# A change to a kernel

A Trainium2 kernel in raw Bass. Each change is traced through the code before it is run; then its result is given, and at the end why.

## The inputs

From the reference program:

~~~python
D_MODEL = 1024
BATCH = 1
SEQ = 512
DEPTH = 1
DEC_BATCH = 8
DEC_SEQ = 1
PAST_LEN = 2048
PAGE_SIZE = 128
D_MIX = 2 * D_MODEL
D_ATTN = D_MIX // 2
D_SSM = D_MIX - D_ATTN
MLA_HEADS = 8
QK_NOPE = 128
QK_ROPE = 64
V_HEAD = D_ATTN // MLA_HEADS
Q_RANK = 384
KV_RANK = 256
ROPE_THETA = 10000.0
SOFTMAX_SCALE = (QK_NOPE + QK_ROPE) ** -0.5
SSD_HEADDIM = 64
SSD_HEADS = D_SSM // SSD_HEADDIM
SSD_GROUPS = 2
HEADS_PER_GROUP = SSD_HEADS // SSD_GROUPS
D_STATE = 128
CONV_W = 4
CONV_DIM = D_SSM + 2 * SSD_GROUPS * D_STATE
CHUNK = 128
Q_BLOCK = 128
EPS = 1e-6
NEG_BIG = -1e30
SPLIT_POINTS = (Q_RANK,
                Q_RANK + KV_RANK,
                Q_RANK + KV_RANK + QK_ROPE,
                Q_RANK + KV_RANK + QK_ROPE + D_ATTN,
                Q_RANK + KV_RANK + QK_ROPE + D_ATTN + D_SSM,
                Q_RANK + KV_RANK + QK_ROPE + D_ATTN + D_SSM + CONV_DIM)
D_IN_PROJ = SPLIT_POINTS[-1] + SSD_HEADS
kernel_name = 'hymba_mla_ssd_decode_step'
~~~

The reference program's inputs, by name, type and shape:

~~~text
x_prompt: float32 [1, 512, 1024]
x_sample: float32 [8, 1, 1024]
cache_ckv: float32 [1, 160, 128, 256]
cache_krope: float32 [1, 160, 128, 64]
state_conv: float32 [1, 8, 3, 1536]
state_ssm: float32 [1, 8, 16, 64, 128]
page_table: int32 [8, 16]
norm_pre: float32 [1, 1024]
w_in: float32 [1, 1024, 4304]
q_a_norm: float32 [1, 384]
w_q_b: float32 [1, 384, 1536]
kv_a_norm: float32 [1, 256]
w_uk: float32 [1, 256, 8, 128]
w_uv: float32 [1, 256, 8, 128]
conv_w: float32 [1, 4, 1536]
conv_b: float32 [1, 1536]
dt_bias: float32 [1, 16]
a_log: float32 [1, 16]
d_skip: float32 [1, 16]
ssm_norm: float32 [1, 1024]
w_out: float32 [1, 2048, 1024]
norm_post: float32 [1, 1024]
~~~

## The kernel

This version passes the check below. Parts that the changes do not touch are left out, as marked.

~~~python
import concourse.bass as bass
from concourse import mybir
from contextlib import ExitStack
F = mybir.dt.float32
R = mybir.dt.float32r
I32 = mybir.dt.int32
ALU = mybir.AluOpType
ACT = mybir.ActivationFunctionType
AX = mybir.AxisListType
P = 128
D = 1024
NT, NB = 512, 8
TT = NT + NB
HALF = TT // 2
KD = D // P
H, NOPE, ROPE, VH = 8, 128, 64, 128
QR, KVR = 384, 256
SH, HD, GR, NS = 16, 64, 2, 128
CH, NCH = 128, 4
XT = 12
PAST, PAGE = 2048, 128
NPAGE = PAST // PAGE
PHYS = 160
SCALE = (NOPE + ROPE) ** -0.5
EPS = 1e-6
NEG = -1e30
TILES = ([("qa", k) for k in range(3)] + [("c", k) for k in range(2)] + [("kd", 0)]
         + [("z", k) for k in range(4)] + [("x", k) for k in range(XT)] + [("z", k) for k in range(4, 16)])
ITEMS = ([("in", j) for j in range(10)] + [("qb", j) for j in range(6)] + [("in", j) for j in range(10, 34)]
         + [("out", m, k) for m in range(8) for k in range(2)])
NIN = 40
UNIT0, _u = [], 0
for _it in ITEMS:
    UNIT0.append(_u)
    _u += {"in": 2, "qb": 4, "out": 0 if _it[-1] == 0 else 2}[_it[0]]
UNIT0.append(_u)
NIN_UNITS = UNIT0[NIN]
PPS = 4
SPG = NPAGE // PPS
NSTEP = 2 * SPG
SLOT = [divmod(16 * 19 + 3 + 44 * n, 16) for n in range(NSTEP)]
TSLOT = [divmod(16 * 19 + 3 + 44 * n + 12, 16) for n in range(NSTEP)]
VSLOT = [divmod(16 * 19 + 3 + 44 * n + 18, 16) for n in range(NSTEP)]
C_PRE, C_QA, C_KV, C_CW, C_CB, C_D, C_SN, C_PN = 0, 8, 11, 13, 61, 73, 81, 89
NCOL = 97
M_ID, M_ONE, M_TRI, M_MQ, M_ML = range(5)
T_E0, T_E1, T_RQ, T_RK = range(4)
NORM_TILES = [8, 3, 2, 4, 4, 8]
NORM_WIDTH = [D, QR, KVR, 512, 512, D]
SQ0 = [sum(NORM_TILES[:i]) for i in range(7)]
SUMS = [7, 2, 1, 0, 0, 6]
SUM0 = [sum(SUMS[:i]) for i in range(7)]
INV0 = [0, 2, 4, 6, 7, 8]
SHARE = 6
TOT0 = [0, 2, 4, 6, 7, 9]
SAMPLE_SSD = [[0], [1], [2], [3], [4], [5, 6], [7], []]
(X_KR, X_DT, X_AC, X_ACT, X_CK, X_RQ, X_QL, X_SELF) = (1, 2, 3, 4, 5, 6, 10, 11)
ZT = {}
XI = {}
# ... lines 60 to 62 left out
TB = TT * 4
A_, B_, C_, D_, K_ = 0, 16 * TB, 32 * TB, 44 * TB, 56 * TB
F_ = K_ + 4 * TB
G_ = F_ + 24576
H_ = G_ + 36864
def build(nc, a):
    ctx = ExitStack()
    BASE = (nc.sbuf_base + 63) // 64 * 64
    def at(name, shape, dt, off):
        return nc.alloc_sbuf_tensor_at(name, shape, dt, offset=BASE + off).ap()
    def sem(name):
        return ctx.enter_context(nc.semaphore(name))
# ... lines 75 to 99 left out
    qn_lo = at("qn_lo", [P, 3, TT], R, C_ + 9 * TB)
    outp = at("outp", [P, 8, TT], F, C_)
    xraw = at("xraw", [P, KD, TT], F, D_)
    q = at("q", [P, XT, TT], F, D_)
    xres = at("xres", [P, KD, TT], F, D_)
    ckv = at("ckv", [P, 2, TT], F, K_)
    krz = [at("krz0", [P, TT], F, K_ + 2 * TB), at("krz1", [P, TT], F, K_ + 3 * TB)]
    w_raw = [at(f"w_raw{s}", [P, 1024], F, F_ + 4096 * s) for s in range(2)]
    w_hi = [at(f"w_hi{s}", [P, 1024], R, F_ + 8192 + 4096 * s) for s in range(2)]
    w_lo = [at(f"w_lo{s}", [P, 1024], R, F_ + 16384 + 4096 * s) for s in range(2)]
    bcs = at("bcs", [P, 4, NB, NS], F, F_)
    hring = at("hring", [P, 2, 8, NS], F, F_ + 16384)
    kpage = at("kpage", [P, 4, PPS, 320], F, G_)
    vpage = at("vpage", [P, 4, PPS, 256], F, G_ + 20480)
    dec = at("dec", [P, 6, NT], F, G_)
    cbt = at("cbt", [P, GR, NT], F, G_ + 12288)
    btok = at("btok", [P, NCH, GR, NS], F, G_ + 16384)
    st = at("st", [P, NCH, D], F, G_ + 20480)
    stS = at("stS", [P, XT, 3, NB], F, H_ + 5 * TB)
    cvs = at("cvs", [P, 2, XT, NB], F, H_ + 5 * TB + 1152)
    v = at("v", [P, NCH, H * VH], F, G_)
    kn = at("kn", [P, 2, NT], F, G_ + 16384)
    pr = at("pr", [P, 2, 1280], F, G_ + 20480)
    pt = at("pt", [P, 1280], F, G_ + 30720)
    r_pre = at("r_pre", [P, TT], F, H_)
    u = [at("u0", [P, TT], F, H_ + TB), at("u1", [P, TT], F, H_ + 2 * TB)]
    sq = [at("sq0", [P, TT], F, H_ + 3 * TB), at("sq1", [P, TT], F, H_ + 4 * TB)]
    xdte = [at("xdte0", [P, 512], F, H_ + 3 * TB), at("xdte1", [P, 512], F, H_ + 4 * TB)]
    sqs = at("sqs", [P, TT], F, H_ + 5 * TB)
    psm = at("psm", [P, PPS * P], F, H_ + 3 * TB)
    ptb = at("ptb", [P, PPS * P], F, H_ + 4 * TB)
    o_lat = at("o_lat", [P, KVR], F, H_ + 5 * TB)
    o = H_ + 6 * TB
    small = {}
    for name, shape in (("cm", [P, 5, P]), ("cols", [P, NCOL]), ("rows", [P, 2, SH]), ("qlp", [P, 2, NB, 32]),
                        ("qrl", [P, NB, 32]), ("qru", [P, NB, 32]), ("ckbc", [P, 2, KVR]), ("olT", [P, 2, 2, P]),
                        ("xlast", [P, XT, 11]), ("dtt", [P, 80]), ("nacum", [P, 64]), ("toend", [P, 64]),
                        ("ealast", [P, 64]), ("nmh", [P, 2, SPG + 1]), ("alpha", [P, NSTEP]), ("rs", [P, NSTEP]), ("lsum", [P, 2]), ("epsc", [P, 1]), ("nmx", [P, 8]),
                        ("rsum", [P, 8])):
        n = 4
# ... lines 140 to 157 left out
    ckbc, olT, xlast, dtt, nacum, toend, ealast = (small[k] for k in ("ckbc", "olT", "xlast", "dtt", "nacum", "toend", "ealast"))
    nmh, alpha, rs, lsum, epsc, nmx, rsum = (small[k] for k in ("nmh", "alpha", "rs", "lsum", "epsc", "nmx", "rsum"))
    def col(c):
        return cols[:, c:c + 1]
    pm = ctx.enter_context(nc.psum_tensor("pm", [P, 4, 512], F))
    px = ctx.enter_context(nc.psum_tensor("px", [P, 4, 512], F))
    ac_dram = nc.dram_tensor("ac_dram", [NCH, SH, CH], F, kind="Internal").ap()
    ds_dram = nc.dram_tensor("ds_dram", [2, SH, NB], F, kind="Internal").ap()
    bc_dram = nc.dram_tensor("bc_dram", [4 * NB, NS], F, kind="Internal").ap()
    s_const = sem("const_loaded")
    s_x = [sem(f"x_loaded{k}") for k in range(4)]
    s_wl = [sem(f"w_loaded{s}") for s in range(2)]
    s_uk = sem("w_ukT_loaded")
    s_pt = sem("page_table_loaded")
    s_kl, s_vl = sem("page_keys_loaded"), sem("page_values_loaded")
    s_out = sem("stored")
    s_acd, s_dsd, s_bcd = sem("acum_in_dram"), sem("dts_in_dram"), sem("bc_in_dram")
    s_ea, s_dx, s_bcs, s_sts = sem("ea_loaded"), sem("dx_loaded"), sem("bcs_loaded"), sem("conv_state_loaded")
    s_ssm, s_xr, s_cv = sem("final_state_stored"), sem("x_reloaded"), sem("conv_tail_stored")
    s_acb = [sem(f"acb_loaded{s}") for s in range(6)]
    s_hl = [sem(f"state_loaded{s}") for s in range(2)]
    s_hst = [sem(f"state_stored{s}") for s in range(2)]
    s_kv = [sem(f"w_uv_loaded{s}") for s in range(2)]
    a_xhi, a_whi, a_sq, a_rt = sem("xw_hi_done"), sem("w_hi_done"), sem("squares_done"), sem("roots_done")
    a_qhi, a_dt, a_silu, a_tap = sem("qn_hi_done"), sem("dt_exp_done"), sem("silu_done"), sem("conv_tap_done")
    a_prob, a_ptb, a_zs = sem("sample_prob_done"), sem("ptb_copied"), sem("z_silu_done")
    a_cvs, a_bct, a_cp, a_dx = sem("conv_sample_silu"), sem("bc_t_copied"), sem("b_cb_copied"), sem("dx_exp_done")
    a_ea, a_dec, a_h, a_mhi = sem("ea_done"), sem("decay_done"), sem("state_decayed"), sem("mix_hi_done")
# ... lines 186 to 207 left out
    halves = [slice(0, HALF), slice(HALF, TT)]
    def steps(i, r=None):
        return [n for n, (item, k) in enumerate(SLOT) if item == i and r in (None, k // 8)]
    def sums(i, r=None):
        return [n for n, (item, k) in enumerate(VSLOT) if item == i and r in (None, k // 8)]
    def quarters_of(h):
        todo = [(b, t) for b in (SAMPLE_SSD[h] if h < H else []) for t in range(8)]
        n = len(todo) // 4
        return [todo[n * k:n * k + n] for k in range(4)]
    def poff(qb):
        return P * qb * (qb + 1) // 2
    def toff(kb):
        return 512 * kb - P * kb * (kb - 1) // 2
    block = ctx.enter_context(nc.Block())
    @block.sync
    def _(sp):
        def load_item(i):
            it, s = ITEMS[i], i % 2
            if i >= 2:
                sp.wait_ge(v_wlo, i - 1)
            if it[0] == "in":
                sp.dma_start(w_raw[s], a["w_in"][it[1]]).then_inc(s_wl[s], 16)
            elif it[0] == "qb":
                sp.dma_start(w_raw[s][:, 0:768], a["w_qb"][it[1]]).then_inc(s_wl[s], 16)
            else:
                sp.dma_start(w_raw[s], a["w_out"][it[1], it[2]]).then_inc(s_wl[s], 16)
        def load_pages(what, n):
            g, p0 = n // SPG, PPS * (n % SPG)
            to, of, done, free = ((kpage, "cache_k", s_kl, p_sc), (vpage, "cache_v", s_vl, p_pn))[what]
            if n:
                sp.wait_ge(free, n)
            for j in range(4):
                for p in range(PPS):
                    at_ = (4 * g + j) * NPAGE + p0 + p
                    index = sp.value_load(ptab[0:1, at_:at_ + 1])
                    sp.dma_start(to[:, j, p, :], a[of][bass.ds(index, 1)].rearrange("a p n -> p (a n)")).then_inc(done, 16)
        sp.dma_start(cols, a["cols"]).then_inc(s_cols, 16)
        for k in range(4):
            sp.dma_start(xraw[:, 2 * k:2 * k + 2, :], a["xT"][:, 2 * k:2 * k + 2, :]).then_inc(s_x[k], 16)
            if k == 0:
                load_item(0)
        sp.dma_start(cm, a["cm"]).then_inc(s_const, 16)
        load_item(1)
        sp.dma_start(rows, a["rows"]).then_inc(s_rows, 16)
        sp.dma_start(rot, a["rot"]).then_inc(s_rot, 16)
        sp.dma_start(cosT, a["cosT"]).then_inc(s_rot, 16)
        sp.dma_start(sinT, a["sinT"]).then_inc(s_rot, 16)
        sp.dma_start(sel, a["sel"]).then_inc(s_rot, 16)
        sp.dma_start(ptab, a["ptab"]).then_inc(s_pt, 16)
        for i in range(NIN):
            if i + 2 < NIN:
                load_item(i + 2)
            if i == 4:
                sp.dma_start(w_ukT, a["w_ukT"]).then_inc(s_uk, 16)
            if i == 15:
                sp.wait_ge(v_dt, 5)
                sp.dma_start(ac_dram.rearrange("c h l -> (c h) l"), acT).then_inc(s_acd, 16)
                sp.dma_start(ds_dram.rearrange("k h b -> (k h) b"), dsT).then_inc(s_dsd, 16)
                sp.wait_ge(s_pt, 16)
            if i in (16, 17):
                load_pages(i - 16, 0)
            for n in steps(i - 1):
                if n + 1 < NSTEP:
                    load_pages(0, n + 1)
            for n in sums(i - 1):
                if n + 1 < NSTEP:
                    load_pages(1, n + 1)
        sp.wait_ge(p_pv, 2)
        sp.dma_start(stS, a["conv_state"]).then_inc(s_sts, 16)
        sp.dma_start(a["o_tail"], a["conv_tail"]).then_inc(s_cv, 16)
        sp.wait_ge(v_ck, 2)
        sp.dma_start(a["o_ckv"], ckv).then_inc(s_out, 16)
        sp.wait_ge(v_aux, X_CK)
        sp.dma_start(a["o_kr"], krz[0][0:ROPE, :]).then_inc(s_out, 16)
        sp.wait_ge(g_last, XT)
        sp.dma_start(a["o_xlast"], xlast).then_inc(s_out, 16)
        sp.wait_ge(p_acc, NIN_UNITS)
        sp.wait_ge(s_acd, 16)
        sp.wait_ge(s_dsd, 16)
        def load_dxs():
            for k in range(2):
                for hh in range(2):
                    sp.dma_start(dxs[64 * hh:64 * hh + 64, k, :, :],
                                 ds_dram[k].rearrange("(t u) b -> u t b", u=2)[hh].partition_broadcast(64)).then_inc(s_dx, 16)
        def load_state(b):
            if b >= 2:
                sp.wait_ge(s_hst[b % 2], 16 * (b // 2))
                sp.wait_ge(v_dot, 8 * (b - 1))
            sp.dma_start(hring[:, b % 2], a["ssm_state"][b]).then_inc(s_hl[b % 2], 16)
        def store_state(b):
            sp.wait_ge(g_h, 8 * b + 8)
            sp.dma_start(a["o_ssms"][b], hring[:, b % 2]).then_inc(s_hst[b % 2], 16)
        def load_acb(h):
            if h >= 6:
                sp.wait_ge(p_y, (h - 6) // 2 + 1)
            sp.dma_start(dec[:, h % 6, :].rearrange("p (c l) -> p c l", c=NCH),
                         ac_dram[:, h, :].partition_broadcast(P)).then_inc(s_acb[h % 6], 16)
# ... lines 305 to 350 left out
    def _(act):
        def hi(i):
            s, n = i % 2, 768 if ITEMS[i][0] == "qb" else 1024
            act.wait_ge(s_wl[s], 16 * (i // 2 + 1))
            if i >= 2 and ITEMS[i - 2][0] == "out" and ITEMS[i - 2][2] == 0:
                act.wait_ge(p_half, ITEMS[i - 2][1] + 1)
            elif i >= 2:
                act.wait_ge(p_acc, UNIT0[i - 1])
            act.activation(w_hi[s][:, 0:n], w_raw[s][:, 0:n], ACT.Copy).then_inc(a_whi, 1)
        def square(inst, j, src):
            n, width = SQ0[inst] + j, NT if inst in (3, 4) else TT
            if inst in (3, 4):
                act.wait_ge(p_st, 2 * NCH)
                if n - SQ0[3] >= 2:
                    act.wait_ge(p_sq, n - SQ0[3] - 1)
            else:
                if inst == 5:
                    act.wait_ge(p_sq, 8)
                need = SUM0[inst] + (max(j - 2, 1) if j >= 2 else 0)
                if need:
                    act.wait_ge(g_sq, need)
            dst = sq[n % 2][:, 0:width]
            if inst == 5:
                dst = dst.rearrange("p (h n) -> p h n", h=2)
            act.activation(dst, src, ACT.Square).then_inc(a_sq, 1)
        def root(inst, dst):
            for h in range(2):
                act.wait_ge(p_ss, (2 * inst if inst < 5 else 6) + h + 1)
                act.activation(dst[:, halves[h]], px[:, h, 0:HALF], ACT.Sqrt, bias=epsc, scale=1.0 / NORM_WIDTH[inst])\
                   .then_inc(a_rt, 1)
        def group_root(g, dst):
            act.wait_ge(p_tot, g + 1)
            act.activation(dst[:, 0:NT], px[:, g, :], ACT.Sqrt, bias=epsc, scale=1.0 / NORM_WIDTH[3 + g]).then_inc(a_rt, 1)
        def tap(t):
            act.wait_ge(v_ev, UNIT0[XI[t]] + 2)
            if t >= 2:
                act.wait_ge(a_silu, t - 1)
            act.activation(u[t % 2][:, 0:NT], xbc[:, t, 0:NT], ACT.Copy, scale=col(C_CW + 4 * t + 3)).then_inc(a_tap, 1)
        def silu_x(t):
            act.wait_ge(v_conv, t + 1)
            act.wait_ge(g_last, t + 1)
            act.activation(xbc[:, t, 0:NT], u[t % 2][:, 0:NT], ACT.Silu, bias=col(C_CB + t)).then_inc(a_silu, 1)
        def silu_z(t):
            act.wait_ge(v_ev, UNIT0[ZT[t]] + 2)
            act.activation(z[:, t, :], z[:, t, :], ACT.Silu).then_inc(a_zs, 1)
        def copy_ptb(n):
            act.wait_ge(p_tr, n + 1)
            if n:
                act.wait_ge(p_pn, n)
            act.activation(ptb, px[:, 2, :], ACT.Copy).then_inc(a_ptb, 1)
        def sample_exp(n):
            g, p = n // SPG, n % SPG
            act.wait_ge(v_smx, n + 1)
            act.activation(alpha[:, n:n + 1], nmh[:, g, p:p + 1], ACT.Exp, bias=nmh[:, g, p + 1:p + 2], scale=-1.0)\
               .then_inc(a_prob, 1)
            if n:
                act.wait_ge(p_tr, n)
            act.activation(psm, px[:, n % 2, :], ACT.Exp, bias=nmh[:, g, p + 1:p + 2],
                           accum_out=rs[:, n:n + 1]).then_inc(a_prob, 1)
        act.wait_ge(s_cols, 16)
        act.wait_ge(g_init, 7)
        for k in range(KD):
            act.wait_ge(s_x[k // 2], 16)
            act.activation(xw_hi[:, k, :], xraw[:, k, :], ACT.Copy, scale=col(C_PRE + k)).then_inc(a_xhi, 1)
            if k == 0:
                hi(0)
            square(0, k, xraw[:, k, :])
        hi(1)
        for i in range(NIN):
            for n in steps(i):
                sample_exp(n)
            for n in range(NSTEP):
                if TSLOT[n][0] == i:
                    copy_ptb(n)
            if i + 2 < NIN:
                hi(i + 2)
            if i == 0:
                root(0, r_pre)
            if i == 3:
                for k in range(3):
                    act.wait_ge(v_ev, 2 * k + 2)
                    square(1, k, first[:, k, :])
            if i == 5:
                root(1, r_q)
                for k in range(2):
                    act.wait_ge(v_ev, 2 * (3 + k) + 2)
                    square(2, k, first[:, 3 + k, :])
            if i == 6:
                root(2, r_kv)
                for k in range(3):
                    act.wait_ge(v_qa, k + 1)
                    act.activation(qn_hi[:, k, :], first[:, k, :], ACT.Copy, scale=col(C_QA + k)).then_inc(a_qhi, 1)
            if i == 10:
                act.wait_ge(v_dt, 1)
                act.activation(dtw[:, 3, :], dtw[:, 2, :], ACT.Exp).then_inc(a_dt, 1)
                act.wait_ge(s_rows, 16)
                act.activation(aexp, rows[:, 1, :], ACT.Exp).then_inc(a_dt, 1)
            if i == 12:
                act.wait_ge(v_dt, 4)
                act.activation(dtw[:, 3, 0:64], dtw[:, 1, 0:64], ACT.Exp).then_inc(a_dt, 1)
                act.activation(ealast, dtw[:, 2, 0:64], ACT.Exp).then_inc(a_dt, 1)
            if i == 17:
                for t in range(4):
# ... lines 454 to 470 left out
        for g in range(2):
            act.wait_ge(p_cb, g + 1)
            act.activation(cbt[:, g, :], px[:, 2 + g, :], ACT.Copy).then_inc(a_cp, 1)
        for t in range(12, 16):
            silu_z(t)
# ... lines 476 to 478 left out
        def decays(h):
            act.wait_ge(g_acm, h + 1)
            for c in range(NCH):
                act.activation(dec[:, h % 6, CH * c:CH * c + CH], dec[:, h % 6, CH * c:CH * c + CH], ACT.Exp,
                               bias=nacum[:, SH * c + h:SH * c + h + 1]).then_inc(a_dec, 1)
        def state_decay(b, t):
            if t == 0:
                act.wait_ge(s_hl[b % 2], 16 * (b // 2 + 1))
            act.activation(hring[:, b % 2, t, :], hring[:, b % 2, t, :], ACT.Copy, scale=dxs[:, 1, t, b:b + 1]).then_inc(a_h, 1)
        decays(0)
        decays(1)
        act.wait_ge(p_bct, 1)
        act.wait_ge(a_silu, XT)
        act.activation(u[1][0:32, 0:P], px[0:32, 2, 0:P], ACT.Copy).then_inc(a_bct, 1)
        act.wait_ge(s_ea, 16 * 6)
        act.activation(ea, ea, ACT.Exp).then_inc(a_ea, 1)
        act.wait_ge(s_dx, 64)
        act.activation(dxs[:, 1], dxs[:, 1], ACT.Exp).then_inc(a_dx, 1)
        def gated_square(t):
            act.wait_ge(g_gate, t + 1)
            square(3 + t // 4, t % 4, xbc[:, t, 0:NT])
# ... lines 500 to 508 left out
        for n in range(8):
            act.wait_ge(p_v, n + 1)
            act.activation(v[:, n % 4, 512 * (n // 4):512 * (n // 4) + 512], pm[:, n % 4, :], ACT.Copy).then_inc(a_v, 1)
        def copy_k(h):
            act.wait_ge(p_k, h + 1)
            if h >= 2:
                act.wait_ge(p_s, 4 * (h - 1))
            act.activation(kn[:, h % 2, :], pm[:, 0, :], ACT.Copy).then_inc(a_k, 1)
        def exps(h, b):
            act.wait_ge(v_m, 4 * h + b + 1)
            if h >= 2:
                act.wait_ge(p_pt, 4 * (h - 1))
            i0, n, k = poff(b), P * (b + 1), 4 * (h % 2) + b
            act.activation(pr[:, h % 2, i0:i0 + n], px[:, b, 0:n], ACT.Exp, bias=nmx[:, k:k + 1], accum_out=rsum[:, k:k + 1])\
               .then_inc(a_p, 1)
        def copy_pt(h, b):
            n_ = 4 * h + b
            act.wait_ge(p_pt, n_ + 1)
            if n_ >= 4:
                act.wait_ge(p_o, n_ - 3)
            act.activation(pt[:, toff(b):toff(b) + 512 - P * b], pm[:, 1 + b % 2, 0:512 - P * b], ACT.Copy).then_inc(a_pt, 1)
        def mix_high(h):
            act.wait_ge(v_mix, h + 1)
            act.activation(mix_hi[:, h, :], u[h % 2], ACT.Copy).then_inc(a_mhi, 1)
        copy_k(0)
        for h in range(H + 1):
# ... lines 535 to 537 left out
            for b in range(4):
# ... lines 539 to 543 left out
                if h < H:
                    exps(h, b)
                    if b == 2:
                        act.wait_ge(v_gm, h + 1)
                        act.activation(mix_hi[:, 8 + h, 0:NT], xbc[:, h, 0:NT], ACT.Copy).then_inc(a_shi, 1)
            if h + 1 < H:
                copy_k(h + 1)
# ... lines 551 to 558 left out
        act.wait_ge(p_tot, 3)
        act.activation(r_pre[:, 0:GR * NB], px[:, 0, 0:GR * NB], ACT.Sqrt, bias=epsc, scale=1.0 / 512).then_inc(a_rt, 1)
        act.wait_ge(v_sn, 1)
        act.activation(mix_hi[:, 8:16, NT:TT], gs, ACT.Copy).then_inc(a_mhi, 1)
        for i in range(NIN, len(ITEMS)):
            if i + 2 < len(ITEMS):
# ... lines 565 to 570 left out
    def _(dve):
        order = [0]
        def link(ins):
            order[0] += 1
            ins.then_inc(v_order, 1)
            dve.wait_ge(v_order, order[0])
        def lo(i):
            s, n = i % 2, 768 if ITEMS[i][0] == "qb" else 1024
            dve.wait_ge(a_whi, i + 1)
            dve.tensor_tensor(w_lo[s][:, 0:n], w_raw[s][:, 0:n], w_hi[s][:, 0:n].bitcast(F), ALU.subtract)\
               .then_inc(v_wlo, 1)
# ... lines 582 to 601 left out
        def inverse(inst, r, parts=(0, 1)):
            for h in (0,) if inst in (3, 4) else parts:
                x = r[:, 0:NT] if inst in (3, 4) else r[:, halves[h]]
                dve.wait_ge(a_rt, TOT0[inst] + h + 1)
                dve.reciprocal(x, x).then_inc(v_r, 1)
                dve.wait_ge(v_r, INV0[inst] + h + 1)
        def rope_k():
            for h in range(2):
                dve.wait_ge(p_aux, X_KR)
                dve.wait_ge(s_rot, 64)
                for src, tab, dst in ((px[:, h, 0:HALF], cosT, sq[0]), (px[:, 2 + h, 0:HALF], sinT, sq[1])):
                    last = dve.tensor_tensor(dst[:, halves[h]], src, tab[:, halves[h]], ALU.mult)
                    if (h, tab) != (1, sinT):
                        link(last)
            last.then_inc(v_aux, 1)
            dve.wait_ge(v_aux, X_KR)
            link(dve.tensor_tensor(krz[0][0:64, :], sq[0][0:64, :], sq[1][0:64, :], ALU.add))
            link(dve.tensor_tensor(krz[1][64:128, :], sq[0][64:128, :], sq[1][64:128, :], ALU.add))
        def rope_q(r):
            dve.wait_ge(p_aux, X_RQ + r)
            for h in range(2):
                last = dve.tensor_tensor(sq[0][:, halves[h]], px[:, 2 * (r % 2) + h, 0:HALF], sinT[:, halves[h]], ALU.mult)
                if h == 0:
                    link(last)
            last.then_inc(v_aux, 1)
            dve.wait_ge(v_aux, X_RQ + r)
            link(dve.tensor_tensor(q[:, 8 + r, :], q[:, 8 + r, :], cosT, ALU.mult))
            dve.tensor_tensor(q[:, 8 + r, :], q[:, 8 + r, :], sq[0], ALU.add).then_inc(v_rq, 1)
            dve.wait_ge(v_rq, r + 1)
        def conv(t):
            dve.wait_ge(a_tap, t + 1)
            b = u[t % 2]
            for s in range(1, 4):
                last = dve.scalar_tensor_tensor(b[:, s:NT], xbc[:, t, 0:NT - s], col(C_CW + 4 * t + 3 - s), b[:, s:NT],
                                                ALU.mult, ALU.add)
                if s < 3:
                    link(last)
            last.then_inc(v_conv, 1)
        def sample_max(n):
            g, p = n // SPG, n % SPG
            dve.wait_ge(p_sc, n + 1)
            link(dve.tensor_reduce(nmx[:, 0:1], px[:, n % 2, :], AX.X, ALU.max, negate=True))
            if p:
                dve.wait_ge(v_smx, n)
            dve.tensor_tensor(nmh[:, g, p + 1:p + 2], nmh[:, g, p:p + 1], nmx[:, 0:1], ALU.min).then_inc(v_smx, 1)
        def sample_sum(n):
            g = n // SPG
            own = lsum[:, g:g + 1]
            dve.wait_ge(a_prob, 2 * n + 2)
            if n:
                dve.wait_ge(v_upd, n)
            link(dve.scalar_tensor_tensor(own, own, alpha[:, n:n + 1], rs[:, n:n + 1], ALU.mult, ALU.add))
            dve.wait_ge(p_pn, n + 1)
            dve.scalar_tensor_tensor(ckbc[:, g, :], ckbc[:, g, :], alpha[:, n:n + 1], px[:, 3, 0:KVR], ALU.mult, ALU.add)\
               .then_inc(v_upd, 1)
            if n % SPG == SPG - 1:
                link(dve.reciprocal(nmx[:, 3:4], own))
                dve.wait_ge(v_upd, n + 1)
                dve.tensor_scalar(o_lat, ckbc[:, g, :], nmx[:, 3:4], None, ALU.mult).then_inc(v_ol, 1)
        def sample_out_t(g):
            dve.wait_ge(p_pv, g + 1)
            dve.tensor_copy(olT[:, :, g, :], px[:, 2, KVR:2 * KVR].rearrange("p (r n) -> p r n", r=2)).then_inc(v_ol, 1)
# ... lines 664 to 671 left out
        for i in range(NIN):
# ... lines 673 to 750 left out
            if i == 18:
                dve.wait_ge(p_aux, X_SELF)
                dve.tensor_scalar(nmh[:, :, 0], px[:, 2, 0:2], -1.0, None, ALU.mult).then_inc(v_aux, 1)
                dve.wait_ge(v_aux, X_SELF)
            for t in range(XT):
# ... lines 756 to 760 left out
        def sample_conv():
            dve.wait_ge(s_sts, 16)
            link(dve.tensor_tensor(cvs[:, 0], xbc[:, :, NT:TT], taps[:, :, 3:4].to_broadcast(new), ALU.mult))
            for k in range(3):
                link(dve.tensor_tensor(cvs[:, 1], stS[:, :, k, :], taps[:, :, k:k + 1].to_broadcast(new), ALU.mult))
                link(dve.tensor_tensor(cvs[:, 0], cvs[:, 0], cvs[:, 1], ALU.add))
            dve.tensor_tensor(cvs[:, 0], cvs[:, 0], cols[:, C_CB:C_CB + XT].unsqueeze(2).to_broadcast(new), ALU.add)\
               .then_inc(v_cs, 1)
        def head_wide(x, c, g):
            return x[:, SH * c + 8 * g:SH * c + 8 * g + 8].unsqueeze(2).to_broadcast([P, 8, HD])
        def wide(x):
            return x.rearrange("p (h e) -> p h e", e=HD)
        def scaled_x(n):
            c, g = n // 2, n % 2
            dve.wait_ge(p_x, n + 1)
            dve.tensor_tensor(wide(xdt[:, c, 512 * g:512 * g + 512]), wide(pm[:, n % 4, :]), head_wide(dtt, c, g), ALU.mult)\
               .then_inc(v_xdt, 1)
        def state(n):
            c, g = n // 2, n % 2
            cs = slice(512 * g, 512 * g + 512)
            if c:
                link(dve.tensor_tensor(wide(u[0][:, 0:512]), wide(st[:, c - 1, cs]), head_wide(ealast, c, g), ALU.mult))
            dve.wait_ge(p_st, n + 1)
            if c:
                dve.tensor_tensor(st[:, c, cs], u[0][:, 0:512], px[:, n % 2, :], ALU.add).then_inc(v_st, 1)
            else:
                dve.tensor_copy(st[:, c, cs], px[:, n % 2, :]).then_inc(v_st, 1)
            dve.wait_ge(v_st, n + 1)
# ... lines 789 to 795 left out
        def head(h):
            dve.wait_ge(a_dec, NCH * (h + 1))
            dve.wait_ge(a_cp, 4)
            dve.tensor_tensor(dec[:, h % 6, :], dec[:, h % 6, :], cbt[:, h // 8, :], ALU.mult).then_inc(v_dm, 1)
        def y_pair(t):
            dve.wait_ge(p_y, t + 1)
            dve.wait_ge(a_ea, 1)
            k = 2 * t % 4
            link(dve.scalar_tensor_tensor(xbc[:, t, 0:NT], xbc[:, t, 0:NT], col(C_D + t), pm[:, k, :], ALU.mult, ALU.add))
            link(dve.tensor_tensor(u[0][:, CH:NT], pm[:, k + 1, CH:NT], ea[:, t, :], ALU.mult))
            dve.tensor_tensor(xbc[:, t, CH:NT], xbc[:, t, CH:NT], u[0][:, CH:NT], ALU.add).then_inc(v_y, 1)
        def sample_dot(b, t):
            dve.wait_ge(s_bcs, 16)
            if 8 * b + t >= 4:
                dot((8 * b + t - 4) // 8, (t - 4) % 8)
        def dot(b, t):
            dve.wait_ge(g_h, 8 * b + t + 1)
            if 8 * b + t:
                dve.wait_ge(v_dot, 8 * b + t)
            dve.tensor_tensor_reduce(out=prod, in0=hring[:, b % 2, t, :], in1=bcs[:, 2 + t // 4, b, :],
                                     scale=1.0, scalar=0.0, op0=ALU.mult, op1=ALU.add,
                                     accum_out=ys[:, t, b:b + 1]).then_inc(v_dot, 1)
# ... lines 818 to 833 left out
        def mask_max(h, b):
            dve.wait_ge(p_s, 4 * h + b + 1)
            link(dve.tensor_tensor(px[:, b, P * b:P * b + P], px[:, b, P * b:P * b + P], cm[:, M_MQ, :], ALU.add))
            dve.tensor_reduce(nmx[:, 4 * (h % 2) + b:4 * (h % 2) + b + 1], px[:, b, 0:P * (b + 1)], AX.X, ALU.max,
                              negate=True).then_inc(v_m, 1)
        def mix_low(h):
            dve.wait_ge(a_mhi, h + 1)
            dve.tensor_tensor(mix_lo[:, h, :], u[h % 2], mix_hi[:, h, :].bitcast(F), ALU.subtract).then_inc(v_mlo, 1)
        for h in range(H + 1):
            quarters = quarters_of(h)
            def inverse_sum(b):
                dve.wait_ge(a_p, 4 * h + b + 1)
                k = 4 * (h % 2) + b
                dve.reciprocal(rsum[:, k:k + 1], rsum[:, k:k + 1]).then_inc(v_rs, 1)
# ... lines 848 to 876 left out
            if h == H - 1:
# ... lines 878 to 881 left out
                link(dve.tensor_tensor(gq, gs, gs, ALU.mult))
                dve.tensor_reduce(gsum, gq.rearrange("p (g t) b -> p g b t", g=GR), AX.X, ALU.add).then_inc(v_gs, 1)
                for s in range(2):
                    dve.wait_ge(s_hst[s], 64)
# ... lines 886 to 929 left out
        def total(inst):
            for j in range(SUMS[inst]):
                pool.wait_ge(a_sq, SQ0[inst] + j + 2)
                if j == 0 and inst:
                    pool.wait_ge(p_ss, 2 * inst if inst < 5 else 6)
                if SUM0[inst] + j:
                    pool.wait_ge(g_sq, SUM0[inst] + j)
                first_in = sq[SQ0[inst] % 2] if j == 0 else sqs
                pool.tensor_tensor(sqs, first_in, sq[(SQ0[inst] + j + 1) % 2], ALU.add).then_inc(g_sq, 1)
# ... lines 939 to 943 left out
        def masked(h):
            pool.wait_ge(s_acb[h % 6], 16 * (h // 6 + 1))
            x = dec[:, h % 6, :].rearrange("p (c l) -> p c l", c=NCH)
            pool.tensor_tensor(x, x, cm[:, M_ML:M_ML + 1, :].to_broadcast([P, NCH, CH]), ALU.add).then_inc(g_acm, 1)
# ... lines 948 to 994 left out
    def _(pe):
        def three(out, wl, wh, xl, xh, start, stop):
            pe.matmul(out, wl, xh, start=start, stop=False)
            pe.matmul(out, wh, xl, start=False, stop=False)
            return pe.matmul(out, wh, xh, start=False, stop=stop)
        def project(i):
# ... lines 1001 to 1005 left out
            for r in range(UNIT0[i + 1] - UNIT0[i]):
# ... lines 1007 to 1011 left out
                for k in range(nk):
# ... lines 1013 to 1019 left out
                    if (i, r, k) == (1, 0, 3):
                        norm_total(0)
                    if 8 * r + k in place:
                        score(place[8 * r + k])
                    if (i, 8 * r + k) in TSLOT:
                        prob_t(TSLOT.index((i, 8 * r + k)))
                    if (i, 8 * r + k) in VSLOT:
                        values(VSLOT.index((i, 8 * r + k)))
                        if VSLOT.index((i, 8 * r + k)) == SPG:
                            o_lat_t(0)
        def norm_total(inst):
            pe.wait_ge(s_const, 16)
            pe.wait_ge(g_sq, SUM0[inst + 1])
            if inst:
                pe.wait_ge(a_rt, TOT0[inst])
            for h in range(2):
                if inst == 5:
                    pe.wait_ge(a_sq, SQ0[6])
                    pe.matmul(px[:, h, 0:HALF], cm[:, M_ONE, :], sq[(SQ0[6] - 1) % 2][:, halves[h]], start=True, stop=False)
                pe.matmul(px[:, h, 0:HALF], cm[:, M_ONE, :], sqs[:, halves[h]], start=inst != 5, stop=True).then_inc(p_ss, 1)
        def score(n):
            g = n // SPG
            if n == 0:
                pe.wait_ge(v_aux, X_SELF)
            if n >= 2:
                pe.wait_ge(a_prob, 2 * n - 2)
            pe.wait_ge(s_kl, 256 * (n + 1))
            out = px[:, n % 2, :].rearrange("p (a k) -> p a k", a=PPS)
            for op in range(4):
                for j in range(4):
                    b, js = 4 * g + j, slice(32 * j, 32 * j + 32)
                    w = (qlp[:, 0, b, :], qlp[:, 1, b, :], qrl[:, b, :], qru[:, b, :])[op]
                    x = kpage[:, j, :, (0, 128, 256, 256)[op]:(128, 256, 320, 320)[op]]
                    half = slice((0, 0, 0, 64)[op], (128, 128, 64, 128)[op])
                    last = pe.matmul(out[js, :, half], w, x, start=op == 0, stop=op == 3)
            last.then_inc(p_sc, 1)
        def prob_t(n):
            pe.wait_ge(a_prob, 2 * n + 2)
            if n:
                pe.wait_ge(a_ptb, n)
            if n == SPG + 1:
                pe.wait_ge(v_ol, 2)
            for p in range(PPS):
                last = pe.transpose(px[:, 2, P * p:P * p + P], psm[:, P * p:P * p + P], cm[:, M_ID, :])
            last.then_inc(p_tr, 1)
        def values(n):
            pe.wait_ge(a_ptb, n + 1)
            pe.wait_ge(s_vl, 256 * (n + 1))
            if n:
                pe.wait_ge(v_upd, n)
            for p in range(PPS):
                for j in range(4):
                    last = pe.matmul(px[32 * j:32 * j + 32, 3, 0:KVR], ptb[:, P * p + 32 * j:P * p + 32 * j + 32],
                                     vpage[:, j, p, :], start=p == 0, stop=p == PPS - 1)
            last.then_inc(p_pn, 1)
        def o_lat_t(g):
            pe.wait_ge(v_ol, 2 * g + 1)
            for r in range(2):
                last = pe.transpose(px[:, 2, KVR + P * r:KVR + P * r + P], o_lat[:, P * r:P * r + P], cm[:, M_ID, :])
            last.then_inc(p_pv, 1)
        def extras(i):
            if i == 5:
                norm_total(1)
            if i == 6:
                norm_total(2)
            if i == 7:
                pe.wait_ge(s_rot, 64)
                pe.wait_ge(a_rt, 6)
                for h in range(2):
                    pe.matmul(px[:, h, 0:HALF], rot[:, T_E1, :], first[:, 5, halves[h]], start=True, stop=True)
                    last = pe.matmul(px[:, 2 + h, 0:HALF], rot[:, T_RK, :], first[:, 5, halves[h]], start=True, stop=True)
                last.then_inc(p_aux, 1)
            if i == 10:
# ... lines 1093 to 1096 left out
            if i == 12:
                pe.wait_ge(v_dt, 2)
                pe.matmul(px[:, 1, 0:64], cm[:, M_TRI, :], dtw[:, 5, 0:64], start=True, stop=True)
                pe.matmul(px[:, 1, 64:128], cm[:, M_ONE, :], dtw[:, 5, 0:64], start=True, stop=True).then_inc(p_aux, 1)
            if i == 13:
                pe.wait_ge(v_dt, 4)
# ... lines 1103 to 1107 left out
            if i == 14:
                pe.wait_ge(v_aux, X_ACT)
                for g in range(2):
                    last = pe.matmul(px[:, 1, KVR * g:KVR * g + KVR], sel[:, g, :], cktok, start=True, stop=True)
                last.then_inc(p_aux, 1)
            if i in (15, 16):
# ... lines 1114 to 1143 left out
        pe.wait_ge(v_ol, 3)
        pe.wait_ge(a_ptb, NSTEP)
        pe.wait_ge(a_silu, XT)
        for k in range(2):
# ... lines 1148 to 1158 left out
        def xs_t(n):
            c, g = n // 2, n % 2
            pe.wait_ge(v_ev, NIN_UNITS)
            if n >= 4:
                pe.wait_ge(v_xdt, n - 3)
            for k in range(4):
                last = pe.transpose(pm[:, n % 4, P * k:P * k + P], xbc[:, 4 * g + k, CH * c:CH * c + CH], cm[:, M_ID, :])
            last.then_inc(p_x, 1)
        def state(n):
            c, g = n // 2, n % 2
            pe.wait_ge(a_cp, 2)
            pe.wait_ge(g_xe, n + 1)
            if n >= 2:
                pe.wait_ge(v_st, n - 1)
            pe.matmul(px[:, n % 2, :], btok[:, c, g, :], xdte[n % 2][:, :], start=True, stop=True).then_inc(p_st, 1)
        xs_t(0)
        xs_t(1)
# ... lines 1176 to 1182 left out
        def square_sum(t):
            pe.wait_ge(a_sq, SQ0[3] + t + 1)
            last = pe.matmul(px[:, t // 4, :], cm[:, M_ONE, :], sq[(SQ0[3] + t) % 2][:, 0:NT], start=t % 4 == 0, stop=t % 4 == 3)
            last.then_inc(p_sq, 1)
            if t % 4 == 3:
                pe.wait_ge(p_sq, t + 1)
                pe.nop().then_inc(p_tot, 1)
# ... lines 1190 to 1226 left out
        last.then_inc(p_os, 1)
        def keys(h):
            if h:
                pe.wait_ge(a_k, h)
            else:
                pe.wait_ge(a_v, 8)
                pe.wait_ge(s_uk, 32)
            for r in range(2):
                last = pe.matmul(pm[:, 0, :], w_uk[:, h, r, :], ckv[:, r, 0:NT], start=r == 0, stop=r == 1)
            last.then_inc(p_k, 1)
        def scores(h):
            pe.wait_ge(a_k, h + 1)
            for b in range(4):
                n = P * (b + 1)
                if h:
                    pe.wait_ge(a_p, 4 * (h - 1) + b + 1)
                pe.matmul(px[:, b, 0:n], q[:, h, P * b:P * b + P], kn[:, h % 2, 0:n], start=True, stop=False)
                pe.matmul(px[:, b, 0:n], q[:, 8 + h // 2, P * b:P * b + P], krz[h % 2][:, 0:n], start=False, stop=True)\
                  .then_inc(p_s, 1)
        def probs_t(h, kb):
            n = 4 * h + kb
            if n >= 2:
                pe.wait_ge(a_pt, n - 1)
            for qb in range(kb, 4):
                pe.wait_ge(g_n, 4 * h + qb + 1)
                i0 = poff(qb) + P * kb
                last = pe.transpose(pm[:, 1 + kb % 2, P * (qb - kb):P * (qb - kb) + P], pr[:, h % 2, i0:i0 + P], cm[:, M_ID, :])
            last.then_inc(p_pt, 1)
        def outs(h, kb):
            pe.wait_ge(a_pt, 4 * h + kb + 1)
            if kb == 0:
                if h:
                    pe.wait_ge(v_mix, h)
            pe.matmul(pm[:, 3, P * kb:NT], v[:, kb, VH * h:VH * h + VH], pt[:, toff(kb):toff(kb) + NT - P * kb],
                      start=kb == 0, stop=kb == 3).then_inc(p_o, 1)
# ... lines 1262 to 1280 left out
        pe.wait_ge(a_p, 4 * H)
        pe.matmul(px[:, 0, 0:GR * NB], cm[:, M_ONE, :], gsum.rearrange("p g b -> p (g b)"), start=True, stop=True).then_inc(p_tot, 1)
        pe.wait_ge(v_mlo, 15)
        pe.wait_ge(v_mix, H)
# ... lines 1285 to 1306 left out
def laid_out(x_prompt, x_sample, cache_ckv, cache_krope, state_conv, state_ssm, page_table, norm_pre, w_in,
# ... lines 1308 to 1312 left out
    def tiles(m):
        return m.reshape(-1, P, m.shape[-1]).transpose(1, 0, 2)
# ... lines 1315 to 1328 left out
    def columns(vec):
        return vec.reshape(-1, P).T
# ... lines 1331 to 1361 left out
    out["cosT"] = np.tile(np.cos(ang), (4, 1)).astype(f)
    out["sinT"] = np.tile(np.sin(ang), (4, 1)).astype(f)
# ... lines 1364 to 1369 left out
OUTS = {"o_y": (P, 8, TT), "o_ckv": (P, 2, TT), "o_kr": (ROPE, TT), "o_xlast": (P, XT, 11), "o_tail": (NB, 2, 1536),
        "o_ssm": (NS, D), "o_ssms": (NB, P, 8, NS)}
def kernel(**inputs):
# ... lines 1373 to 1378 left out
    a = {k: nc.dram_tensor(f"in_{k}", x.shape, mybir.dt.from_np(x.dtype), kind="ExternalInput").ap()
         for k, x in arrays.items()}
    for k, shape in OUTS.items():
        a[k] = nc.dram_tensor(k, shape, F, kind="ExternalOutput").ap()
    build(nc, a).close()
    got = run_bass_kernel_spmd(nc, [{f"in_{k}": x for k, x in arrays.items()}], core_ids=[0]).results[0]
    def rows_of(x):
        return x.transpose(2, 1, 0).reshape(x.shape[2], -1)
# ... lines 1387 to 1394 left out
~~~

## The check

Each version is built for the chip and then run in the instruction-level simulator with its race detector on. The run must end, and the outputs must be finite and agree with the reference within bounds. A version can fail by a data race, a semaphore race, a deadlock, NaN or inf, wrong values, a read of memory that it has not written, or a refusal by the build. The simulator fills memory that was never written with NaN and refuses most reads of bytes that still belong to an earlier tile. The race detector takes semaphore waits and drains, with what follows from them, as order. Queue order serves between TensorE's matmuls and transposes, except in the row-tile case below; on another engine it does not order a compute instruction's write after an earlier compute instruction's read, whatever the distance. It also counts as data races, when nothing orders them, two engines on one PSUM bank and 32-partition quadrant, reads included; two matmuls from different row tiles of one tiling mode into one bank and quadrant; and two Pool instructions in which different Q7 cores both read or both write the same 16 partitions, the cores being counted from each operand's start partition. A wait on an engine's compute instruction covers its earlier compute instructions. Most reads of SBUF or PSUM bytes last written under another tensor's name are refused, padding included.

## Change 1, to the kernel above

~~~diff
--- before.py
+++ after.py
@@ -35,12 +35,12 @@
     _u += {"in": 2, "qb": 4, "out": 0 if _it[-1] == 0 else 2}[_it[0]]
 UNIT0.append(_u)
 NIN_UNITS = UNIT0[NIN]
-PPS = 4
+PPS = 2
 SPG = NPAGE // PPS
 NSTEP = 2 * SPG
-SLOT = [divmod(16 * 19 + 3 + 44 * n, 16) for n in range(NSTEP)]
-TSLOT = [divmod(16 * 19 + 3 + 44 * n + 12, 16) for n in range(NSTEP)]
-VSLOT = [divmod(16 * 19 + 3 + 44 * n + 18, 16) for n in range(NSTEP)]
+SLOT = [divmod(16 * 19 + 3 + 20 * n, 16) for n in range(NSTEP)]
+TSLOT = [divmod(16 * 19 + 3 + 20 * n + 10, 16) for n in range(NSTEP)]
+VSLOT = [divmod(16 * 19 + 3 + 20 * n + 16, 16) for n in range(NSTEP)]
 C_PRE, C_QA, C_KV, C_CW, C_CB, C_D, C_SN, C_PN = 0, 8, 11, 13, 61, 73, 81, 89
 NCOL = 97
 M_ID, M_ONE, M_TRI, M_MQ, M_ML = range(5)
@@ -109,8 +109,8 @@
     w_lo = [at(f"w_lo{s}", [P, 1024], R, F_ + 16384 + 4096 * s) for s in range(2)]
     bcs = at("bcs", [P, 4, NB, NS], F, F_)
     hring = at("hring", [P, 2, 8, NS], F, F_ + 16384)
-    kpage = at("kpage", [P, 4, PPS, 320], F, G_)
-    vpage = at("vpage", [P, 4, PPS, 256], F, G_ + 20480)
+    kpage = at("kpage", [P, 2, 4, PPS, 320], F, G_)
+    vpage = at("vpage", [P, 2, 4, PPS, 256], F, G_ + 20480)
     dec = at("dec", [P, 6, NT], F, G_)
     cbt = at("cbt", [P, GR, NT], F, G_ + 12288)
     btok = at("btok", [P, NCH, GR, NS], F, G_ + 16384)
@@ -169,7 +169,7 @@
     s_wl = [sem(f"w_loaded{s}") for s in range(2)]
     s_uk = sem("w_ukT_loaded")
     s_pt = sem("page_table_loaded")
-    s_kl, s_vl = sem("page_keys_loaded"), sem("page_values_loaded")
+    s_kl, s_vl = [[sem(f"page_{w}_loaded{s}") for s in range(2)] for w in ("keys", "values")]
     s_out = sem("stored")
     s_acd, s_dsd, s_bcd = sem("acum_in_dram"), sem("dts_in_dram"), sem("bc_in_dram")
     s_ea, s_dx, s_bcs, s_sts = sem("ea_loaded"), sem("dx_loaded"), sem("bcs_loaded"), sem("conv_state_loaded")
@@ -234,13 +234,13 @@
         def load_pages(what, n):
             g, p0 = n // SPG, PPS * (n % SPG)
             to, of, done, free = ((kpage, "cache_k", s_kl, p_sc), (vpage, "cache_v", s_vl, p_pn))[what]
-            if n:
-                sp.wait_ge(free, n)
+            if n >= 2:
+                sp.wait_ge(free, n - 1)
             for j in range(4):
                 for p in range(PPS):
                     at_ = (4 * g + j) * NPAGE + p0 + p
                     index = sp.value_load(ptab[0:1, at_:at_ + 1])
-                    sp.dma_start(to[:, j, p, :], a[of][bass.ds(index, 1)].rearrange("a p n -> p (a n)")).then_inc(done, 16)
+                    sp.dma_start(to[:, n % 2, j, p, :], a[of][bass.ds(index, 1)].rearrange("a p n -> p (a n)")).then_inc(done[n % 2], 16)
         sp.dma_start(cols, a["cols"]).then_inc(s_cols, 16)
         for k in range(4):
             sp.dma_start(xraw[:, 2 * k:2 * k + 2, :], a["xT"][:, 2 * k:2 * k + 2, :]).then_inc(s_x[k], 16)
@@ -264,14 +264,16 @@
                 sp.dma_start(ac_dram.rearrange("c h l -> (c h) l"), acT).then_inc(s_acd, 16)
                 sp.dma_start(ds_dram.rearrange("k h b -> (k h) b"), dsT).then_inc(s_dsd, 16)
                 sp.wait_ge(s_pt, 16)
-            if i in (16, 17):
-                load_pages(i - 16, 0)
+            if i in (15, 16, 17):
+                for what in range(2):
+                    if i < 17:
+                        load_pages(what, i - 15)
             for n in steps(i - 1):
-                if n + 1 < NSTEP:
-                    load_pages(0, n + 1)
+                if n + 2 < NSTEP:
+                    load_pages(0, n + 2)
             for n in sums(i - 1):
-                if n + 1 < NSTEP:
-                    load_pages(1, n + 1)
+                if n + 2 < NSTEP:
+                    load_pages(1, n + 2)
         sp.wait_ge(p_pv, 2)
         sp.dma_start(stS, a["conv_state"]).then_inc(s_sts, 16)
         sp.dma_start(a["o_tail"], a["conv_tail"]).then_inc(s_cv, 16)
@@ -397,7 +399,7 @@
             act.wait_ge(p_tr, n + 1)
             if n:
                 act.wait_ge(p_pn, n)
-            act.activation(ptb, px[:, 2, :], ACT.Copy).then_inc(a_ptb, 1)
+            act.activation(ptb, px[:, 2, 0:PPS * P], ACT.Copy).then_inc(a_ptb, 1)
         def sample_exp(n):
             g, p = n // SPG, n % SPG
             act.wait_ge(v_smx, n + 1)
@@ -405,7 +407,7 @@
                .then_inc(a_prob, 1)
             if n:
                 act.wait_ge(p_tr, n)
-            act.activation(psm, px[:, n % 2, :], ACT.Exp, bias=nmh[:, g, p + 1:p + 2],
+            act.activation(psm, px[:, n % 2, 0:PPS * P], ACT.Exp, bias=nmh[:, g, p + 1:p + 2],
                            accum_out=rs[:, n:n + 1]).then_inc(a_prob, 1)
         act.wait_ge(s_cols, 16)
         act.wait_ge(g_init, 7)
@@ -417,11 +419,9 @@
             square(0, k, xraw[:, k, :])
         hi(1)
         for i in range(NIN):
-            for n in steps(i):
-                sample_exp(n)
-            for n in range(NSTEP):
-                if TSLOT[n][0] == i:
-                    copy_ptb(n)
+            for place, do, n in sorted([(SLOT[n], 0, n) for n in range(NSTEP)] + [(TSLOT[n], 1, n) for n in range(NSTEP)]):
+                if place[0] == i:
+                    (sample_exp, copy_ptb)[do](n)
             if i + 2 < NIN:
                 hi(i + 2)
             if i == 0:
@@ -640,7 +640,7 @@
         def sample_max(n):
             g, p = n // SPG, n % SPG
             dve.wait_ge(p_sc, n + 1)
-            link(dve.tensor_reduce(nmx[:, 0:1], px[:, n % 2, :], AX.X, ALU.max, negate=True))
+            link(dve.tensor_reduce(nmx[:, 0:1], px[:, n % 2, 0:PPS * P], AX.X, ALU.max, negate=True))
             if p:
                 dve.wait_ge(v_smx, n)
             dve.tensor_tensor(nmh[:, g, p + 1:p + 2], nmh[:, g, p:p + 1], nmx[:, 0:1], ALU.min).then_inc(v_smx, 1)
@@ -1043,13 +1043,13 @@
                 pe.wait_ge(v_aux, X_SELF)
             if n >= 2:
                 pe.wait_ge(a_prob, 2 * n - 2)
-            pe.wait_ge(s_kl, 256 * (n + 1))
-            out = px[:, n % 2, :].rearrange("p (a k) -> p a k", a=PPS)
+            pe.wait_ge(s_kl[n % 2], 64 * PPS * (n // 2 + 1))
+            out = px[:, n % 2, 0:PPS * P].rearrange("p (a k) -> p a k", a=PPS)
             for op in range(4):
                 for j in range(4):
                     b, js = 4 * g + j, slice(32 * j, 32 * j + 32)
                     w = (qlp[:, 0, b, :], qlp[:, 1, b, :], qrl[:, b, :], qru[:, b, :])[op]
-                    x = kpage[:, j, :, (0, 128, 256, 256)[op]:(128, 256, 320, 320)[op]]
+                    x = kpage[:, n % 2, j, :, (0, 128, 256, 256)[op]:(128, 256, 320, 320)[op]]
                     half = slice((0, 0, 0, 64)[op], (128, 128, 64, 128)[op])
                     last = pe.matmul(out[js, :, half], w, x, start=op == 0, stop=op == 3)
             last.then_inc(p_sc, 1)
@@ -1064,13 +1064,13 @@
             last.then_inc(p_tr, 1)
         def values(n):
             pe.wait_ge(a_ptb, n + 1)
-            pe.wait_ge(s_vl, 256 * (n + 1))
+            pe.wait_ge(s_vl[n % 2], 64 * PPS * (n // 2 + 1))
             if n:
                 pe.wait_ge(v_upd, n)
             for p in range(PPS):
                 for j in range(4):
                     last = pe.matmul(px[32 * j:32 * j + 32, 3, 0:KVR], ptb[:, P * p + 32 * j:P * p + 32 * j + 32],
-                                     vpage[:, j, p, :], start=p == 0, stop=p == PPS - 1)
+                                     vpage[:, n % 2, j, p, :], start=p == 0, stop=p == PPS - 1)
             last.then_inc(p_pn, 1)
         def o_lat_t(g):
             pe.wait_ge(v_ol, 2 * g + 1)
~~~

### Trace

1. Hunks in order.
 - `PPS` 4→2, so `SPG` is 8 and `NSTEP` 16; places are 307+20n, +10, +16.
 - `kpage`/`vpage` gain a two-slot dimension at the same offsets.
 - `s_kl`, `s_vl` become pairs by parity.
 - `load_pages`: frees on `n - 1`, writes slot `n % 2`, increments `done[n % 2]`.
 - SP loop: steps 0 and 1 are loaded at i = 15 and 16; later loads are `n + 2`.
 - ACT: `copy_ptb` and `sample_exp` narrow to `PPS*P`, in place order.
 - DVE: `sample_max` narrows.
 - PE: `score` and `values` take the slot and `64 * PPS * (n // 2 + 1)`.
 - By derivation: `psm`, `ptb`, `nmh`, `alpha`, `rs`.

2. Places. n=0: S 307=(19,3), T 317=(19,13), V 323=(20,3). n=1: (20,7), (21,1), (21,7). n=8: S 467=(29,3), T (29,13), V (30,3). n=15: S 607=(37,15), T 617=(38,9), V 623=(38,15). Items 19 to 39 are "in" items with two units of eight k, and every place has k below 16 and an item below 40. All 16 steps are therefore placed. The S, T and V residues also never coincide, since a difference of 10, 16 or 6 is not a multiple of 20.

3. Space. `kpage` is 2·4·2·320·4 = 20480 bytes and `vpage` 2·4·2·256·4 = 16384, summing to 36864 = `H_ - G_`, so neither overlaps the other or leaves G_. `psm` and `ptb` shrink to 1024 bytes. `nmh` grows from 40 to 72 bytes, `alpha` and `rs` from 32 to 64 each: 96 more. With TB=2080, G_ = 149376, H_ = 186240 and o = 198720; the listed small tensors come to 13064 before and 13160 after, ending at 211880 plus BASE. The Trainium skill's SBUF page gives about 208 KiB usable, 212992. That leaves about 1,000 for the rounding and for whatever else the left-out lines place; those lines are not shown, so the sum cannot be completed, but growth is only 96 bytes.

4. Does every step get its pages? SP at i=15 loads keys and values 0, at i=16 loads both for 1; at i=17 the inner test blocks any load. `steps(i - 1)` gives n=0 at i=20, loading 2; n=13 at (35,7) loads 15 at i=36. For values, n=13 is V 583=(36,7), loading 15 at i=37. Steps 14 and 15 add nothing. Each step 0..15 is loaded once, and `p0 = 2*(n % 8)` spans pages 0..15 for each group.

5. Can a load overwrite a slot still read? Load n waits `free >= n - 1`, that is, step n-2's `last.then_inc` has fired. For n=2 it waits `p_sc >= 1`, for n=15 `p_sc >= 14`, score(13), same parity. The increment sits on the last matmul, and the skill's TensorE page has matmuls complete in order, so all reads of that slot are over.

6. Can the counts mix? One step issues 4·2 = 8 DMAs of 16, 128; `64 * PPS` is 128. score(0) waits 128 on sem 0, score(1) 128 on sem 1, score(15) 128·8 = 1024 on sem 1. The skill's DMA page warns that two transfers in flight on one semaphore can satisfy a partial threshold. Here step n+2 on a semaphore is issued only after `p_sc` or `p_pn` showed step n consumed, which needed its full count. Within a step the full total is awaited. Parity sems keep steps n and n+1 apart, which one sem would not.

7. Could SP block weights that PE needs? In iteration i `load_item(i + 2)` precedes the waits, which concern PE work in item i-1. Score(n) at item i-1 needs pages n, issued in iterations long before, and weights already issued. For n=2, S 347=(21,11), pages issued at i=20. No cycle on SP.

8. ACT order. Item 19: S0, T0. Item 21: T1 at 1, S2 at 11; the sort puts the copy first. Without it, sample_exp(2) waits `p_tr >= 2`, available at (21,1), but its `v_smx` wait needs score(2) at (21,11), past values(1) at (21,7), which waits `a_ptb >= 2`. The sorted list issues copy_ptb(1) before it, so that cycle is avoided. Item 37: T14 597=(37,5), then S15. `hi(i + 2)` comes after, and waits only for item i's units.

9. DVE against PE. V(n) and S(n+1) are four places apart and can share a half (item 20: 3 and 7). The DVE call order of `sample_max` and `sample_sum` there is left out. Max first: PE's score(1) waits `s_kl` and no DVE sum. Generally score(n+1) waits `a_prob >= 2n`, exp(n-1), and values(n) waits sum(n-1), whose place is 20 earlier. Sum first: it waits `p_pn`, which precedes score(n+1) on PE. Either order runs. T lies 10 past S, always in a later half, so an evacuation ahead of the max in S's half does not block either.

10. Banks px 0/1. score(n) waits `a_prob >= 2n-2`, whose last increment is exp(n-2); that exp followed max(n-2). exp(n) and score(n+1) touch different banks. score(1) moves from (21,15) to (20,7), after the X_SELF wait that score(0) took; earlier printed px readers are counted below X_SELF. Extras beyond item 16 are left out.

11. Bank 2. prob_t now writes columns 0..255, o_lat_t 256..511: disjoint bytes but one bank. values(8) waits `a_ptb >= 9`, so copy_ptb(8) is over before o_lat_t(0). prob_t(9), n == SPG+1, waits `v_ol >= 2`, which follows DVE's read into `olT`. Where DVE calls sample_out_t(0) is left out. Bank 3: values(n) waits `v_upd >= n`, the DVE read of n-1.

12. Shapes and written bytes. `out` is [P,2,128]; keys [P,2,128], with op 2 and 3 [.,2,64] into the halves; op 0 sets `start` over all 256 columns of its quadrant first. Values start at p=0 and stop at p=1. exp, max and copy read 0:256 only, exactly what was written; columns 256..511 of the score banks stay unread. psm is guarded by `p_tr >= n`, ptb by `p_pn >= n`. nmh reaches column 8 of 9, with column 0 of both groups set at X_SELF.

13. Earlier first loads: values into G_+20480 go from i=17 to i=15, keys from 16 to 15. At i=15 SP has passed `v_wlo >= 16`, hence items through 13, and `v_dt >= 5`. Is another tensor in G_ still live? All printed G_ tenants (`dec`, `cbt`, `btok`, `st`, `v`, `kn`, `pr`, `pt`) are later. Printed `first`, `q`, `ckv`, `krz` uses show no G_ placement, but lines 75 to 99 are left out, so this stays a residual risk.

14. Weighing. No printed line fails. The riskiest access is the page load of step n+2 over slot `n % 2`, closed by `sp.wait_ge(free, n - 1)`; next is the earlier first load into G_, for which no conflict is visible. The forecast is a pass.

Verdict before the run: it passes the check (chance of passing: 79 in 100).

### Result

The version passed the check. It also gave the right result on a Trainium2 chip.

## Why change 1 passed

A near version deadlocked:

~~~text
DeadlockException: Deadlock detected!
simulate(): machine quiescent with 19 timeline(s) still parked — deadlock:
  core 0 I-2378: parked on SemWait { wait: SyncWait { sync_type: semaphore, id: 171, ant_name: Some("sample_max_done"), wait_mode: sem_ge_imm, wait_value: Some(3), wait_reg: None }, receive_overhead_ns: 8 }
  core 0 I-3518: parked on SemWait { wait: SyncWait { sync_type: semaphore, id: 205, ant_name: Some("page_values_done"), wait_mode: sem_ge_imm, wait_value: Some(2), wait_reg: None }, receive_overhead_ns: 7 }
[cut]
~~~

From that version to this one:

~~~diff
--- before.py
+++ after.py
@@ -39,7 +39,7 @@
 SPG = NPAGE // PPS
 NSTEP = 2 * SPG
-SLOT = [divmod(16 * 19 + 3 + 22 * n, 16) for n in range(NSTEP)]
-TSLOT = [divmod(16 * 19 + 3 + 22 * n + 12, 16) for n in range(NSTEP)]
-VSLOT = [divmod(16 * 19 + 3 + 22 * n + 18, 16) for n in range(NSTEP)]
+SLOT = [divmod(16 * 19 + 3 + 20 * n, 16) for n in range(NSTEP)]
+TSLOT = [divmod(16 * 19 + 3 + 20 * n + 10, 16) for n in range(NSTEP)]
+VSLOT = [divmod(16 * 19 + 3 + 20 * n + 16, 16) for n in range(NSTEP)]
 C_PRE, C_QA, C_KV, C_CW, C_CB, C_D, C_SN, C_PN = 0, 8, 11, 13, 61, 73, 81, 89
 NCOL = 97
@@ -420,9 +420,7 @@
         hi(1)
         for i in range(NIN):
-            for n in steps(i):
-                sample_exp(n)
-            for n in range(NSTEP):
-                if TSLOT[n][0] == i:
-                    copy_ptb(n)
+            for place, do, n in sorted([(SLOT[n], 0, n) for n in range(NSTEP)] + [(TSLOT[n], 1, n) for n in range(NSTEP)]):
+                if place[0] == i:
+                    (sample_exp, copy_ptb)[do](n)
             if i + 2 < NIN:
                 hi(i + 2)
~~~

The easiest break is the order of ACT's two sample jobs when one item holds `copy_ptb(n-1)` and `sample_exp(n)`. PE runs by place: in item 21, `prob_t(1)` at 1, `values(1)` at 7, `score(2)` at 11. `values(1)` waits `a_ptb` 2 from `copy_ptb(1)`. `sample_exp(2)` waits `v_smx` 3, which needs `score(2)`. ACT must therefore issue the copy first, and `sorted([(SLOT[n], 0, n) ...` does so.

The near version issued every `sample_exp` of an item before any `copy_ptb`. With its spacing of 22, item 21 holds T1 at 5, V1 at 11 and S2 at 15. ACT parks on `sample_max_done` 3, which is `sample_exp(2)`. `copy_ptb(1)` sits behind it, so `values(1)` never starts and `page_values_done` never reaches 2. The second printed wait is likely `sample_sum(1)` on DVE; the message does not name its engine.

The new spacing alone is no cure: at 20, item 21 again holds T1 and S2. Spacing 20 with the old loops is not run. In the passing kernel, 44 places between steps and T at +12 left 32 places from T(n-1) to S(n), so they never shared an item.

The rule, that a parked wait holds later work on its queue while PE follows places, comes from the code and the message.

The trace in hindsight. The forecast was right. Step 8 decided it: it ran item 21 and found the cycle that the sort avoids, which the near version's message shows. One false statement, also in step 8: `hi(i + 2)` "waits only for item i's units". It also waits `s_wl[s]` for the weight load; that load is issued in SP's iteration i before the page waits, so nothing changes. Steps 3, 9, 10, 11 and 13 leaned on left-out lines: the base and rounding, the DVE call order, the extras, the call of `sample_out_t(0)`, and other tenants of G_. The pass settles these for this version: the build had space, and no hang, race or overwrite was reported.

To carry over. When software-pipelined steps are packed closer, list for each item the place order on the producing engine and the issue order on every consumer queue; a consumer that groups work by kind can park on a later step ahead of the copy that an earlier step needs.
